# Start-up loads of x and the first norm gain split into smaller pieces, with the first norm's row products reordered to match the transposes

A Trainium2 kernel in raw Bass, reviewed for correctness before it was run.

## The reference

~~~python
import jax, jax.numpy as jnp
from jax import lax
import numpy as np
D_MODEL = 2048
BATCH = 1
SEQ = 256
DEPTH = 2
N_MIXERS = 2
GRID_W = 64
NORM_EPS = 1e-6
MLSTM_HEADS = 4
MLSTM_V_DIM = D_MODEL // MLSTM_HEADS
MLSTM_QK_DIM = MLSTM_V_DIM // 2
MLSTM_CHUNK = 128
MLSTM_F_BIAS_LO = 3.0
MLSTM_F_BIAS_HI = 6.0
MLSTM_IN = 2 * MLSTM_HEADS * MLSTM_QK_DIM + 2 * MLSTM_HEADS * MLSTM_V_DIM + 4 * MLSTM_HEADS
ATTN_HEAD_DIM = 128
ATTN_Q_HEADS = D_MODEL // ATTN_HEAD_DIM
ATTN_KV_HEADS = 4
ATTN_GROUPS = ATTN_Q_HEADS // ATTN_KV_HEADS
ATTN_Q_BLOCK = 128
ROPE_THETA = 10000.0
ATTN_IN = (ATTN_Q_HEADS + 2 * ATTN_KV_HEADS) * ATTN_HEAD_DIM
PEER_HEADS = 8
PEER_N_KEYS = 128
PEER_EXPERTS = PEER_N_KEYS ** 2
PEER_TOPK = 16
PEER_QUERY_DIM = 256
PEER_HALF = PEER_QUERY_DIM // 2
PEER_TOKEN_BLOCK = 128
PEER_V_SCALE = PEER_HEADS ** -0.5
kernel_name = "hybrid_mlstm_axialgqa_peer_encoder"
def rms_norm(x, g):
    xf = x.astype(jnp.float32)
    y = xf * lax.rsqrt(jnp.mean(xf * xf, axis=-1, keepdims=True) + NORM_EPS)
    return (y * g.astype(jnp.float32)).astype(x.dtype)
def mlstm_chunkwise(q, k, v, ig, fg):
    B, H, S, dk = q.shape
    dv = v.shape[-1]
    L = MLSTM_CHUNK
    nc = S // L
    def chunks(a):
        return jnp.moveaxis(a.reshape(B, H, nc, L, *a.shape[3:]), 2, 0)
    lower = jnp.tril(jnp.ones((L, L), dtype=bool))
    def step(carry, inp):
        C, n, m = carry
        q_, k_, v_, i_, f_ = inp
        b = jnp.cumsum(jax.nn.log_sigmoid(f_), axis=-1)
        log_d = jnp.where(lower, b[..., :, None] - b[..., None, :] + i_[..., None, :], -jnp.inf)
        m_inter = b + m[..., None]
        m_t = jnp.maximum(m_inter, jnp.max(log_d, axis=-1))
        dmat = jnp.exp(log_d - m_t[..., None])
        inter = jnp.exp(m_inter - m_t)
        s = jnp.einsum('bhtd,bhsd->bhts', q_, k_) * dmat
        num = jnp.einsum('bhts,bhsv->bhtv', s, v_) + inter[..., None] * jnp.einsum('bhvd,bhtd->bhtv', C, q_)
        den = jnp.sum(s, axis=-1) + inter * jnp.einsum('bhd,bhtd->bht', n, q_)
        h = num / jnp.maximum(jnp.abs(den), jnp.exp(-m_t))[..., None]
        b_last = b[..., -1]
        log_w = b_last[..., None] - b + i_
        m_new = jnp.maximum(b_last + m, jnp.max(log_w, axis=-1))
        w = jnp.exp(log_w - m_new[..., None])
        decay = jnp.exp(b_last + m - m_new)
        C = decay[..., None, None] * C + jnp.einsum('bhs,bhsv,bhsd->bhvd', w, v_, k_)
        n = decay[..., None] * n + jnp.einsum('bhs,bhsd->bhd', w, k_)
        return (C, n, m_new), h
    init = (jnp.zeros((B, H, dv, dk), jnp.float32),
            jnp.zeros((B, H, dk), jnp.float32),
            jnp.zeros((B, H), jnp.float32))
    _, h = lax.scan(step, init, (chunks(q), chunks(k), chunks(v), chunks(ig), chunks(fg)))
    return jnp.moveaxis(h, 0, 2).reshape(B, H, S, dv)
def mlstm_mixer(xn, w_in, gate_bias, head_norm, w_out):
    B, S, _ = xn.shape
    H = MLSTM_HEADS
    nqk = H * MLSTM_QK_DIM
    nv = H * MLSTM_V_DIM
    proj = xn @ w_in
    q, k, v, o, gates = jnp.split(proj, [nqk, 2 * nqk, 2 * nqk + nv, 2 * nqk + 2 * nv], axis=-1)
    def heads(a, d):
        return a.reshape(B, S, H, d).transpose(0, 2, 1, 3).astype(jnp.float32)
    q = heads(q, MLSTM_QK_DIM) * (MLSTM_QK_DIM ** -0.5)
    k = heads(k, MLSTM_QK_DIM)
    v = heads(v, MLSTM_V_DIM)
    g = (gates.reshape(B, S, 4, H).astype(jnp.float32) + gate_bias.astype(jnp.float32)).transpose(2, 0, 3, 1)
    h_fwd = mlstm_chunkwise(q, k, v, g[0], g[1])
    flip = lambda a: jnp.flip(a, axis=2)
    h_bwd = flip(mlstm_chunkwise(flip(q), flip(k), flip(v), flip(g[2]), flip(g[3])))
    h = h_fwd + h_bwd
    h = h * lax.rsqrt(jnp.mean(h * h, axis=-1, keepdims=True) + NORM_EPS) * head_norm.astype(jnp.float32)[None, :, None, :]
    h = h.transpose(0, 2, 1, 3).reshape(B, S, nv) * jax.nn.sigmoid(o.astype(jnp.float32))
    return h.astype(xn.dtype) @ w_out
def axial_rope(S):
    rows = S // GRID_W
    row = jnp.repeat(jnp.arange(rows, dtype=jnp.float32), GRID_W)
    col = jnp.tile(jnp.arange(GRID_W, dtype=jnp.float32), rows)
    n_freq = ATTN_HEAD_DIM // 4
    freqs = ROPE_THETA ** (-jnp.arange(n_freq, dtype=jnp.float32) / n_freq)
    ang = jnp.concatenate([row[:, None] * freqs, col[:, None] * freqs], axis=-1)
    return jnp.cos(ang), jnp.sin(ang)
def apply_rope(x, cos, sin):
    xp = x.reshape(*x.shape[:-1], -1, 2)
    x1, x2 = xp[..., 0], xp[..., 1]
    c = cos[None, :, None, :]
    s = sin[None, :, None, :]
    return jnp.stack([x1 * c - x2 * s, x1 * s + x2 * c], axis=-1).reshape(x.shape)
def attn_mixer(xn, w_in, q_norm, k_norm, w_out):
    B, S, _ = xn.shape
    nq = ATTN_Q_HEADS * ATTN_HEAD_DIM
    nkv = ATTN_KV_HEADS * ATTN_HEAD_DIM
    proj = xn @ w_in
    q, k, v = jnp.split(proj, [nq, nq + nkv], axis=-1)
    cos, sin = axial_rope(S)
    q = apply_rope(rms_norm(q.reshape(B, S, ATTN_Q_HEADS, ATTN_HEAD_DIM), q_norm).astype(jnp.float32), cos, sin)
    k = apply_rope(rms_norm(k.reshape(B, S, ATTN_KV_HEADS, ATTN_HEAD_DIM), k_norm).astype(jnp.float32), cos, sin)
    q = (q * (ATTN_HEAD_DIM ** -0.5)).astype(xn.dtype)
    k = k.astype(xn.dtype)
    v = v.reshape(B, S, ATTN_KV_HEADS, ATTN_HEAD_DIM)
    nb = S // ATTN_Q_BLOCK
    qb = jnp.moveaxis(q.reshape(B, nb, ATTN_Q_BLOCK, ATTN_KV_HEADS, ATTN_GROUPS, ATTN_HEAD_DIM), 1, 0)
    def block(q_blk):
        s = jnp.einsum('bqkgd,bskd->bkgqs', q_blk, k, preferred_element_type=jnp.float32)
        p = jax.nn.softmax(s, axis=-1).astype(v.dtype)
        return jnp.einsum('bkgqs,bskd->bqkgd', p, v)
    o = lax.map(block, qb)
    o = jnp.moveaxis(o, 0, 1).reshape(B, S, nq)
    return o @ w_out
def peer(xn, wq, k1, k2, u, v):
    B, S, D = xn.shape
    q = (xn @ wq).reshape(B, S, PEER_HEADS, 2, PEER_HALF)
    s1 = jnp.einsum('bshd,nd->bshn', q[..., 0, :], k1, preferred_element_type=jnp.float32)
    s2 = jnp.einsum('bshd,nd->bshn', q[..., 1, :], k2, preferred_element_type=jnp.float32)
    t1, i1 = lax.top_k(s1, PEER_TOPK)
    t2, i2 = lax.top_k(s2, PEER_TOPK)
    cand_s = (t1[..., :, None] + t2[..., None, :]).reshape(B, S, PEER_HEADS, PEER_TOPK * PEER_TOPK)
    cand_i = (i1[..., :, None] * PEER_N_KEYS + i2[..., None, :]).reshape(B, S, PEER_HEADS, PEER_TOPK * PEER_TOPK)
    top_s, pos = lax.top_k(cand_s, PEER_TOPK)
    idx = jnp.take_along_axis(cand_i, pos, axis=-1)
    gate = jax.nn.softmax(top_s, axis=-1)
    nblk = (B * S) // PEER_TOKEN_BLOCK
    E = PEER_HEADS * PEER_TOPK
    xb = xn.reshape(nblk, PEER_TOKEN_BLOCK, D)
    ib = idx.reshape(nblk, PEER_TOKEN_BLOCK, E)
    gb = gate.reshape(nblk, PEER_TOKEN_BLOCK, E)
    def block(args):
        x_blk, i_blk, g_blk = args
        act = jax.nn.gelu(jnp.einsum('td,ted->te', x_blk, u[i_blk], preferred_element_type=jnp.float32))
        return jnp.einsum('te,ted->td', (g_blk * act).astype(v.dtype), v[i_blk])
    return lax.map(block, (xb, ib, gb)).reshape(B, S, D)
def setup_inputs(seed: int = 0) -> dict:
    key = jax.random.key(seed)
    ks = jax.random.split(key, 17)
    n_a = (DEPTH + N_MIXERS - 1) // N_MIXERS
    n_b = DEPTH // N_MIXERS
    f32 = jnp.float32
    nrm = lambda k, shape, scale: jax.random.normal(k, shape, f32) * scale
    gain = lambda k, shape: 1.0 + 0.05 * jax.random.normal(k, shape, f32)
    nq = ATTN_Q_HEADS * ATTN_HEAD_DIM
    f_bias = jnp.linspace(MLSTM_F_BIAS_LO, MLSTM_F_BIAS_HI, MLSTM_HEADS, dtype=f32)
    base = jnp.array([0.0, 1.0, 0.0, 1.0], f32)[:, None] * f_bias[None, :]
    return {
        'x': nrm(ks[0], (BATCH, SEQ, D_MODEL), 1.0),
        'ln_mix': gain(ks[1], (DEPTH, D_MODEL)),
        'ln_ffn': gain(ks[2], (DEPTH, D_MODEL)),
        'mlstm_w_in': nrm(ks[3], (n_a, D_MODEL, MLSTM_IN), D_MODEL ** -0.5),
        'mlstm_gate_bias': base[None] + nrm(ks[4], (n_a, 4, MLSTM_HEADS), 0.1),
        'mlstm_head_norm': gain(ks[5], (n_a, MLSTM_HEADS, MLSTM_V_DIM)),
        'mlstm_w_out': nrm(ks[6], (n_a, MLSTM_HEADS * MLSTM_V_DIM, D_MODEL), (MLSTM_HEADS * MLSTM_V_DIM) ** -0.5),
        'attn_w_in': nrm(ks[7], (n_b, D_MODEL, ATTN_IN), D_MODEL ** -0.5),
        'attn_q_norm': gain(ks[8], (n_b, ATTN_HEAD_DIM)),
        'attn_k_norm': gain(ks[9], (n_b, ATTN_HEAD_DIM)),
        'attn_w_out': nrm(ks[10], (n_b, nq, D_MODEL), nq ** -0.5),
        'peer_wq': nrm(ks[11], (DEPTH, D_MODEL, PEER_HEADS * PEER_QUERY_DIM), D_MODEL ** -0.5),
        'peer_k1': nrm(ks[12], (DEPTH, PEER_N_KEYS, PEER_HALF), PEER_HALF ** -0.5),
        'peer_k2': nrm(ks[13], (DEPTH, PEER_N_KEYS, PEER_HALF), PEER_HALF ** -0.5),
        'peer_u': nrm(ks[14], (DEPTH, PEER_EXPERTS, D_MODEL), D_MODEL ** -0.5),
        'peer_v': nrm(ks[15], (DEPTH, PEER_EXPERTS, D_MODEL), PEER_V_SCALE),
    }
def reference(x, ln_mix, ln_ffn, mlstm_w_in, mlstm_gate_bias, mlstm_head_norm, mlstm_w_out,
              attn_w_in, attn_q_norm, attn_k_norm, attn_w_out,
              peer_wq, peer_k1, peer_k2, peer_u, peer_v):
    for layer in range(DEPTH):
        j = layer // N_MIXERS
        h = rms_norm(x, ln_mix[layer])
        if layer % N_MIXERS == 0:
            x = x + mlstm_mixer(h, mlstm_w_in[j], mlstm_gate_bias[j], mlstm_head_norm[j], mlstm_w_out[j])
        else:
            x = x + attn_mixer(h, attn_w_in[j], attn_q_norm[j], attn_k_norm[j], attn_w_out[j])
        h = rms_norm(x, ln_ffn[layer])
        x = x + peer(h, peer_wq[layer], peer_k1[layer], peer_k2[layer], peer_u[layer], peer_v[layer])
    return x
_drawn_inputs = setup_inputs
def setup_inputs(seed=0):
    import zlib
    import numpy as np
    out = dict(_drawn_inputs(seed))
    spreads = {}
    factors = {'attn_q_norm': 4.857, 'attn_k_norm': 4.643}
    for name, (base, spread) in spreads.items():
        noise = np.random.default_rng([zlib.crc32(name.encode()), seed]).standard_normal(out[name].shape)
        drawn = base * np.exp(spread * noise) if base else spread * noise
        out[name] = __import__('jax').numpy.asarray(drawn.astype(out[name].dtype))
    for name, factor in factors.items():
        out[name] = (out[name] * factor).astype(out[name].dtype)
    return out
~~~

## The kernel before

This version passed the check below.

Parts that the change does not touch are left out, as marked.

~~~python
import concourse.bass as bass
from concourse import mybir
from contextlib import ExitStack
import numpy as np
F32 = mybir.dt.float32
F32R = mybir.dt.float32r
U32 = mybir.dt.uint32
ALU = mybir.AluOpType
ACT = mybir.ActivationFunctionType
AX = mybir.AxisListType
P = 128
GRID_W = 64
EPS = 1e-6
ROPE_THETA = 10000.0
MASKED = -1e30
GELU_C = float(np.sqrt(2.0 / np.pi))
GELU_A = 0.044715
C_ID, C_IOTA, C_POW = 0, 128, 144
C_COS = C_POW + 8
C_SIN = C_COS + 256
C_GELU = C_SIN + 128
C_KEPT = C_GELU + 8
M_TRI, M_ONES, M_MASK = 0, 256, 384
M_SEL = M_MASK + 4 * 256
M_ALL = M_SEL + 8 * 128
C_TRI, C_ONES, C_MASK, C_SEL = (C_KEPT + m for m in (M_TRI, M_ONES, M_MASK, M_SEL))
C_ALL = C_KEPT + M_ALL
# ... lines 28 to 64 left out
def trunk_kernel(nc, consts, x, ln_mix, ln_ffn, m_w_in, m_gate_bias, m_head_norm, m_w_out,
                 a_w_in, a_q_norm, a_k_norm, a_w_out, wq, k1T, k2T, uv_tab, out):
    D = x.shape[-1]
    KT = D // P
    NB = x.shape[1] // P
    T = NB * P
    M_HEADS, M_V = m_head_norm.shape[1:]
    M_QK = M_V // 2
    NQK, NV = M_HEADS * M_QK, M_HEADS * M_V
    DH = a_q_norm.shape[-1]
    A_HEADS = a_w_out.shape[1] // DH
    A_KV = (a_w_in.shape[2] // DH - A_HEADS) // 2
    HEADS = wq.shape[1]
    TOPK = 16
    CH = 512
    QK = KT // 4
    SLOT = QK * CH
    NUV = NDIAG = 6
    RING = 2 * NUV
    UNITS = NB * HEADS
    assert SLOT == D and NB == 2 and T == 256 and M_V == CH and DH == P
    with ExitStack() as ctx:
        def sb(name, cols, dt=F32, rows=P):
            return ctx.enter_context(nc.sbuf_tensor(name, [rows, cols], dt))
        placed = {}
        def sb_placed(name, cols):
            placed[name] = -(-nc.sbuf_base // 32) * 32
            return sb(name, cols)
        def parts_in(name, cols, host, at=0):
            return nc.alloc_sbuf_tensor_at(name, [P, cols], F32R, offset=placed[host] + 4 * at)
        def sem(name):
            return ctx.enter_context(nc.semaphore(name))
# ... lines 97 to 102 left out
        wq_more = sb_placed("wq_more", 2 * D)
        gain = sb("gain", D)
        bias = sb("bias", 16)
        small = sb("small", 40)
# ... lines 107 to 113 left out
        gelu_c = const[:, C_GELU:C_GELU + 1]
        xb = [x_sb[:, b * D:(b + 1) * D] for b in range(NB)]
        ring = [ring_sb[:, s * SLOT:(s + 1) * SLOT] for s in range(RING)]
        w_parts = parts_in("w_parts", 8 * SLOT, "ring_sb")
        w_lo_of = [w_parts[:, 2 * j * SLOT:(2 * j + 1) * SLOT] for j in range(4)]
# ... lines 119 to 123 left out
        w_gate_hi, w_gate_lo = (w_gate_parts[:, i * KT * 16:(i + 1) * KT * 16] for i in range(2))
        gatesT = ring[10][0:16, 0:T]
        xn = [arena[:, b * D:(b + 1) * D] for b in range(NB)]
        yT = arena[:, 2 * D:4 * D].rearrange("p (k t) -> p k t", t=T)
        ssq, ms, rstd = small[:, 0:2], small[:, 8:10], small[:, 16:18]
        ssq4 = small[:, 24:32]
        EXPERTS = uv_tab.shape[1]
        uv_rows = uv_tab.rearrange("l e d -> (l e) d")
        uv_halves = uv_tab.rearrange("l e (h d) -> (l e h) d", h=2)
        banks = [ctx.enter_context(nc.psum_tensor(f"bank{i}", [P, CH], F32)) for i in range(8)]
        acc, trb, mis = banks[0:4], banks[4:6], banks[6:8]
        consts_in, shared_in, gain_in = sem("consts_in"), sem("shared_in"), sem("gain_in")
        x_in = [sem("x_in0"), sem("x_in1")]
        keys_in, wg_in, qkg_in = sem("keys_in"), sem("wg_in"), sem("qkg_in")
        dve_done, act_done = sem("dve_done"), sem("act_done")
        ssq_ready, ms_ready, rstd_ready, xn_ready = sem("ssq_ready"), sem("ms_ready"), sem("rstd_ready"), sem("xn_ready")
        tr_full = [sem("tr_full_act"), sem("tr_full_dve")]
        tr_out = [sem("tr_out_act"), sem("tr_out_dve")]
        tr_hi = sem("tr_hi")
        w_landed = [sem(f"w_landed{j}") for j in range(4)]
        w_hi = sem("w_hi")
        w_lo = [sem(f"w_lo{j}") for j in range(4)]
        w_used = sem("w_used")
        first_full = sem("first_full")
        acc_out = sem("acc_out")
        y_ready, ssq4_ready = sem("y_ready"), sem("ssq4_ready")
        first_y_ready = sem("first_y_ready")
        n2_half_ready = sem("n2_half_ready")
        x0_first_in, gain_first_in = sem("x0_first_in"), sem("gain_first_in")
        wg_hi, wg_lo, gT_full, gT_ready = sem("wg_hi"), sem("wg_lo"), sem("gT_full"), sem("gT_ready")
        gates_full, exp_in, exp_out, ls_ready, cum_full = (sem(n) for n in ("gates_full", "exp_in", "exp_out", "ls_ready", "cum_full"))
        a_ready, bc_full, bc_used = sem("a_ready"), sem("bc_full"), sem("bc_used")
        negm_ready, en_ready, decay_ready = sem("negm_ready"), sem("en_ready"), sem("decay_ready")
        s_full, s_used, p_ready = sem("s_full"), sem("s_used"), sem("p_ready")
        h_full, h_out, msh_ready, rh_ready, h_ready = (sem(n) for n in ("h_full", "h_out", "msh_ready", "rh_ready", "h_ready"))
        sq_ready, msq_ready, rq_ready, qk_ready = (sem(n) for n in ("sq_ready", "msq_ready", "rq_ready", "qk_ready"))
        as_full, amax_ready, ap_ready, an_ready, o_full, o_hi, o_out = (sem(n) for n in ("as_full", "amax_ready", "ap_ready", "an_ready", "o_full", "o_hi", "o_out"))
        wq_odd_landed = [sem("wq_odd_landed0"), sem("wq_odd_landed1")]
        wq_even_landed = [sem("wq_even_landed0"), sem("wq_even_landed1")]
        wq0_landed = [sem("wq0_landed0"), sem("wq0_landed1")]
        rq_full, rq_out, sc_full, sc_out = (sem(n) for n in ("rq_full", "rq_out", "sc_full", "sc_out"))
        top_ready, gexp_ready, idx_ready, idx_taken = (sem(n) for n in ("top_ready", "gexp_ready", "idx_ready", "idx_taken"))
        idx_first_ready = sem("idx_first_ready")
        uv_landed = [sem(f"uv_landed{s}") for s in range(NUV)]
        last_v_landed = sem("last_v_landed")
        dot_done = sem("dot_done")
        v_used = sem("v_used")
        keys_landed = [sem(f"keys_landed{j}") for j in range(4)]
        bank_done = sem("bank_done")
        gates_ready, diag_ready = sem("gates_ready"), sem("diag_ready")
        x_out, stored = sem("x_out"), sem("stored")
        mproj = arena[:, :].rearrange("p (b n) -> p b n", b=NB)
# ... lines 176 to 179 left out
        def m_D(u):
            return mproj[:, u // 8, (u % 8) * T:(u % 8 + 1) * T]
        m_PT = ring[11].rearrange("p (h s t) -> p h s t", h=M_HEADS, s=NB)
        g_sb, gf, ge, gd, gr, gz, gz2, gp = (sb(f"gate{i}", 32) for i in range(8))
        gls, ga, gB = sb("gls", 16), sb("ga", 16), sb("gB", 16)
        aT = keysT[0:8, 0:T]
        m_M, m_negM, m_nm, m_en, m_den, m_dn, m_rr = (sb(f"m_stat{i}", 16) for i in range(7))
        h_ssq, h_ms, h_r = sb("h_ssq", 8), sb("h_ms", 8), sb("h_r", 8)
        h_junk = ring[10][:, 0:CH]
        h_bank = [acc[0], acc[1], mis[0], mis[1]]
        H_ORDER = [(b, h) for b in range(NB) for h in range(M_HEADS - 1)] + [(b, M_HEADS - 1) for b in range(NB)]
# ... lines 191 to 199 left out
        a_gcos, a_gsin = ([[shared[:, m * 512 + (2 * i + b) * P:m * 512 + (2 * i + b + 1) * P] for b in range(NB)]
                           for i in range(2)] for m in range(2))
        a_kT = ring[10][:, 0:A_KV * T].rearrange("p (k t) -> p k t", t=T)
        a_P = [ring[11][:, i * 512:(i + 1) * 512].rearrange("p (b s) -> p b s", b=NB) for i in range(2)]
        a_PT = [ring[11][:, 1024 + i * 512:1024 + (i + 1) * 512].rearrange("p (s t) -> p s t", s=NB) for i in range(2)]
        a_mx, a_nmx, a_sum, a_rs = (sb(f"a_stat{i}", 4) for i in range(4))
        q_ssq, q_ms, q_r = sb("q_ssq", 8), sb("q_ms", 8), sb("q_r", 40)
# ... lines 207 to 213 left out
        taken = [0]
        def tile(cols, dt=F32):
            taken[0] += cols
            assert taken[0] <= M_ALL
            t = shared[:, taken[0] - cols:taken[0]]
            return t.bitcast(dt) if dt is not F32 else t
        q_T, onehot = tile(2 * 2 * P), tile(512)
# ... lines 221 to 232 left out
        uv_slot = [ring_sb[:, 2 * i * SLOT:(2 * i + 2) * SLOT] for i in range(NUV)]
        u_slot, v_slot = ring[0::2], ring[1::2]
        LAYER_TILES = UNITS * TOPK
        def slot_of(gu, k):
# ... lines 237 to 240 left out
        FIRST_QUERY_SLOT = 5
        wq0_slot = [ring[2 * FIRST_QUERY_SLOT + i].rearrange("p (k n) -> p k n", n=2 * P) for i in range(2)]
        GR = {}
        n_groups = 0
# ... lines 245 to 257 left out
        def wait_groups(eng, first, n):
            for par in range(2):
                last = max((g for g in range(first, first + n) if g % 2 == par), default=None)
                if last is not None:
                    eng.wait_ge(tr_out[par], last // 2 + 1)
        def copy_group(eng, copy, g, dst, cols=512, rows=P):
            eng.wait_ge(tr_full[g % 2], g // 2 + 1)
            src = trb[g % 2][0:rows, 0:cols]
            if len(dst.shape) == 3:
                src = src.rearrange("p (k t) -> p k t", t=dst.shape[2])
            copy(dst, src).then_inc(tr_out[g % 2], 1)
        FIRST_ROWS = [(0, 0), (0, 1), (1, 0), (1, 1), (0, 2), (1, 2), (0, 3), (1, 3)]
        def norm_dst(g, of, name=None):
            b, q = FIRST_ROWS[g] if name == "n0" else (g // 4, g % 4)
            return of[:, 4 * q:4 * q + 4, b * P:(b + 1) * P]
        def y_group(l, c, b):
# ... lines 274 to 277 left out
        SPLIT = {name: 8 * i for i, name in enumerate(("n0", "h", "n2"))}
# ... lines 279 to 289 left out
        def w_raw(c, j):
            if isinstance(c, int) and c == 16:
                return arena[:, (2 + j) * D:(3 + j) * D]
            if isinstance(c, int) and c == 17 and j < 2:
                return ring[10 + j]
            return ring[2 * j]
        def hi_weights(act, c, quarters):
            for j in quarters:
# ... lines 298 to 327 left out
        W_CH = {"m_in": (0, 12), "m_out": (12, 4), "a_in": (16, 6), "a_out": (22, 4)}
        M_CHUNKS = 16
        ALL_CHUNKS = 26
        waits_passed = {"pool": sem("pool_waits_passed"), "dve": sem("dve_waits_passed")}
        def settle(eng):
            eng.sem_inc(waits_passed["pool" if eng is pool_engine[0] else "dve"], 1)
        pool_engine = [None]
        block = ctx.enter_context(nc.Block())
        @block.sync
        def _(sp):
            sp.dma_start(xb[0][:, 0:CH], x[0, 0:P, 0:CH]).then_inc(x0_first_in, 16)
            def load_quarter(w, columns, dst, j, landed=w_landed):
                sp.dma_start(dst.rearrange("p (k n) -> p k n", n=CH),
                             w[j * CH:(j + 1) * CH, columns].rearrange("(k p) n -> p k n", p=P)).then_inc(landed[j], 16)
            def load_chunks(w, first, n, column=0, skip=0):
                with sp.Fori(skip, n) as c:
                    for j in range(4):
                        sp.wait_ge(w_used, c * 4 + (4 * first + j + 1))
                        load_quarter(w, bass.ds(c * CH + column * CH, CH), ring[2 * j], j)
            def load_queries(l):
                keys = [k1T, k2T]
                for i in range(2):
                    if l:
                        sp.wait_ge(sc_out, HEADS + 1)
                    sp.dma_start(keysT[:, i * P:(i + 1) * P], keys[i][l]).then_inc(keys_in, 16)
                rows = wq.rearrange("l h p n -> (l h p) n")
                def load(h, slots, landed):
                    for i in range(2):
                        sp.dma_start(slots[i].rearrange("p k n -> p (k n)"),
                                     rows[bass.ds(h * P + l * HEADS * P, P), i * SLOT:(i + 1) * SLOT]).then_inc(landed[i], 16)
                load(0, wq0_slot, wq0_landed)
                for h in range(1, HEADS):
                    if h > 2:
                        sp.wait_ge(rq_full, h + l * (HEADS + 1))
                    if h % 2:
                        load(h, wq_odd, wq_odd_landed)
                    else:
                        load(h, wq_even, wq_even_landed)
            load_quarter(m_w_in[0], slice(0, CH), ring[0], 0)
            sp.dma_start(xb[0][:, CH:D], x[0, 0:P, CH:D]).then_inc(x_in[0], 16)
            sp.dma_start(gain[:, CH:D], ln_mix[0, CH:D].partition_broadcast(P)).then_inc(gain_in, 16)
            load_quarter(m_w_in[0], slice(0, CH), ring[2], 1)
            sp.dma_start(xb[1], x[0, P:2 * P, :]).then_inc(x_in[1], 16)
            for j in range(2, 4):
                load_quarter(m_w_in[0], slice(0, CH), ring[2 * j], j)
            load_chunks(m_w_in[0], *W_CH["m_in"], skip=1)
            load_chunks(m_w_out[0], *W_CH["m_out"])
            sp.wait_ge(h_ready, 8)
            load_queries(0)
            for i, g in enumerate((a_q_norm, a_k_norm)):
                sp.dma_start(qkgain[:, i * P:(i + 1) * P], g[0].partition_broadcast(P)).then_inc(qkg_in, 16)
            sp.wait_ge(rq_full, HEADS + 1)
            sp.wait_ge(v_used, NUV + LAYER_TILES - 10)
            for j in range(4):
                if j == 1:
                    sp.wait_ge(v_used, NUV + LAYER_TILES - 2)
                load_quarter(a_w_in[0], slice(4 * CH, 5 * CH), w_raw(16, j), j, keys_landed)
                sp.sem_inc(w_landed[j], 16)
            for j in range(2):
                load_quarter(a_w_in[0], slice(5 * CH, 6 * CH), w_raw(17, j), j)
            for j in range(2, 4):
                sp.wait_ge(w_used, 4 * 17 + j + 1)
                load_quarter(a_w_in[0], slice(5 * CH, 6 * CH), w_raw(17, j), j)
            load_chunks(a_w_in[0], W_CH["a_in"][0] + 2, 4)
            load_chunks(a_w_out[0], *W_CH["a_out"])
            sp.wait_ge(o_full, A_HEADS)
            load_queries(1)
            sp.wait_ge(x_out, 4 * (NB + 1))
            sp.dma_start(out[0, 0:P, :], xb[0]).then_inc(stored, 16)
            for n in range(4):
                sp.wait_ge(x_out, 4 * (NB + 1) + n + 1)
                sp.dma_start(out[0, P:2 * P, n * CH:(n + 1) * CH], xb[1][:, n * CH:(n + 1) * CH]).then_inc(stored, 16)
            sp.wait_ge(stored, 16 * 5)
        @block.gpsimd
        def _(pool):
            pool_engine[0] = pool
            minus_half = const[:, C_POW:C_POW + 8]
            def first_rows():
                for b in range(NB):
                    for q in range(4):
                        if (b, q) == (0, 0):
                            pool.wait_ge(x0_first_in, 16)
                            pool.wait_ge(gain_first_in, 16)
                        elif (b, q) == (0, 1):
                            pool.wait_ge(x_in[0], 16)
                            pool.wait_ge(gain_in, 16)
                        elif q == 0:
                            pool.wait_ge(x_in[1], 16)
                        cols = slice(q * CH, (q + 1) * CH)
                        nc.gpsimd.tensor_tensor(xn[b][:, cols], xb[b][:, cols], gain[:, cols],
                                                ALU.mult).then_inc(first_y_ready if q < 3 else xn_ready, 1)
            def rsqrt_of(out_, in_, n):
                return nc.gpsimd.tensor_tensor(out_, in_, minus_half[:, 0:n], ALU.pow)
            def norm(s, blocks=range(NB)):
                for b in blocks:
                    pool.wait_ge(ms_ready, 2 * s + b + 1)
                    rsqrt_of(rstd[:, b:b + 1], ms[:, b:b + 1], 1).then_inc(rstd_ready, 1)
            def gathers(l):
                quarters = 4 + 4 * (M_CHUNKS if l == 0 else ALL_CHUNKS)
                for u in range(UNITS):
                    gu, par = l * UNITS + u, u % 2
                    if u == 0:
                        pool.wait_ge(idx_first_ready, l + 1)
                    for k in range(TOPK):
                        if k == (8 if u == 0 else 0):
                            pool.wait_ge(idx_ready, gu + 1)
                            nc.gpsimd.tensor_copy(idx_cur[par][:, :], idx_next[:, :]).then_inc(idx_taken, 1)
                            pool.wait_ge(idx_taken, gu + 1)
                        rows_at = idx_first if u == 0 and k < 8 else idx_cur[par]
                        if u == 0 and k < 4:
                            pool.wait_ge(w_used, quarters - 3 + k)
                        if l == 0 and u == HEADS + 2 and k == 2:
                            norm(2, [0])
                        if u == 0 and k == FIRST_QUERY_SLOT:
                            norm(2 * l + 1, [1])
                            pool.wait_ge(rq_full, l * (HEADS + 1) + 2)
                        pool.wait_ge(v_used, gu * TOPK + (k + 1))
                        at = slot_of(gu, k)
                        if is_last(u, k):
                            for half, (dst, landed) in enumerate(((u_slot[at], uv_landed[at]), (v_slot[at], last_v_landed))):
                                nc.gpsimd.indirect_dma_start(
                                    out=dst, out_offset=None, in_=uv_halves,
                                    in_offset=bass.IndirectOffsetOnAxis(ap=idx_half[:, half:half + 1], axis=0),
                                ).then_inc(landed, 16)
                            continue
                        nc.gpsimd.indirect_dma_start(
                            out=uv_slot[at], out_offset=None, in_=uv_rows,
                            in_offset=bass.IndirectOffsetOnAxis(ap=rows_at[:, k:k + 1], axis=0),
                        ).then_inc(uv_landed[at], 16)
            first_rows()
            pool.wait_ge(consts_in, 16)
            norm(0)
            for b in range(NB):
                pool.wait_ge(msh_ready, b + 1)
                rsqrt_of(h_r[:, 4 * b:4 * b + 4], h_ms[:, 4 * b:4 * b + 4], 4).then_inc(rh_ready, 1)
            norm(1, [0])
            gathers(0)
            norm(2, [1])
            for n in range(5):
                pool.wait_ge(msq_ready, n + 1)
                rsqrt_of(q_r[:, 8 * n:8 * n + 8], q_ms[:, :], 8).then_inc(rq_ready, 1)
            norm(3, [0])
            gathers(1)
        @block.scalar
        def _(act):
            st = Steps(act, act_done)
            copy = nc.scalar.copy
            act.sem_inc(acc_out, 4)
            gains = [ln_mix[0], m_head_norm[0].rearrange("h v -> (h v)"), ln_ffn[0], ln_mix[1], ln_ffn[1]]
            def load_gain(i):
                act.dma_start(gain[:, :], gains[i].partition_broadcast(P)).then_inc(gain_in, 16)
            def square(s, b):
                if s == 0:
                    act.wait_ge(x_in[b], 16)
                    if b == 0:
                        act.wait_ge(x0_first_in, 16)
                else:
                    act.wait_ge(x_out, 4 * (NB * (s // 2 - 1) + b + 1))
                junk = arena[:, (4 + b) * D:(5 + b) * D] if s == 0 else xn[b]
                nc.scalar.activation(junk, xb[b], ACT.Square, accum_out=ssq[:, b:b + 1]).then_inc(ssq_ready, 1)
            def square_part(l, c, b):
                n = 8 * l + 2 * c + b
                act.wait_ge(acc_out, 4 + 2 * (M_CHUNKS if l == 0 else ALL_CHUNKS) - 8 + 2 * c + b + 1)
                if n:
                    act.wait_ge(ssq4_ready, n)
                nc.scalar.activation(sq_junk, xb[b][:, c * CH:(c + 1) * CH], ACT.Square,
                                     accum_out=ssq4[:, 4 * b + c:4 * b + c + 1]).then_inc(ssq4_ready, 1)
            def output_chunks(l, first):
                for c in range(3):
                    for b in range(NB):
                        square_part(l, c, b)
                    hi_weights(act, first + c + 1, [3])
                    if c < 2:
                        hi_weights(act, first + c + 2, [0])
                        copy_y(act, copy, l, c, 1)
                        hi_weights(act, first + c + 2, [1, 2])
            def split_ahead(c, quarters=3):
                hi_weights(act, c, [3])
                hi_weights(act, c + 1, range(quarters))
            def project_chunk(dst, pair, par, func=ACT.Copy, split=split_ahead):
                c = pair * 2 + par
                split(c)
                for b in range(NB):
                    if b == 0:
                        act.wait_ge(first_full, c + 1)
                    else:
                        act.wait_ge(w_used, c * 4 + 8)
                    nc.scalar.activation(dst[:, b, bass.ds(pair * (2 * CH) + par * CH, CH)],
                                         acc[2 * par + b][:, :], func, scale=rstd[:, b:b + 1]).then_inc(acc_out, 1)
            def project(dst, c0, c1, func=ACT.Copy):
                with act.Fori(c0 // 2, c1 // 2) as pair:
                    for par in range(2):
                        project_chunk(dst, pair, par, func)
            act.dma_start(gain[:, 0:CH], gains[0][0:CH].partition_broadcast(P)).then_inc(gain_first_in, 16)
            act.dma_start(const[:, :], consts[:, 0:C_KEPT]).then_inc(consts_in, 16)
            hi_groups(act, copy, "n0", [0])
# ... lines 524 to 526 left out
            act.dma_start(w_gate.rearrange("p (k n) -> p k n", n=16),
                          m_w_in[0, :, 2 * NQK + 2 * NV:].rearrange("(k p) n -> p k n", p=P)).then_inc(wg_in, 16)
            act.dma_start(bias[:, :], m_gate_bias[0].rearrange("t h -> (t h)").partition_broadcast(P)).then_inc(wg_in, 16)
            hi_groups(act, copy, "n0", [2, 3])
            hi_weights(act, 0, [2])
# ... lines 532 to 537 left out
            copy(w_gate_hi[:, :], w_gate).then_inc(wg_hi, 1)
            act.wait_ge(xn_ready, 2)
            load_gain(1)
            act.dma_start(shared[:, 0:M_ALL], consts[:, C_KEPT:C_ALL]).then_inc(shared_in, 16)
# ... lines 542 to 549 left out
            def split_among_copies(c):
                hi_weights(act, c, [3])
                for q in range(3):
# ... lines 553 to 555 left out
                    if c == 5 and q == 0:
                        copy_group(act, copy, GR["a"], aT, cols=T, rows=8)
            assert GR["qk"] % 2 == 0 and GR["a"] % 2 == 0
            project_chunk(mproj, 2, 0, split=split_among_copies)
# ... lines 560 to 595 left out
            def peer(l):
                def router_query(h, blocks=slice(0, NB)):
                    n = h + (l * (HEADS + 1) + 1) if blocks != slice(0, 1) else l * (HEADS + 1)
                    lo, hi = blocks.start, blocks.stop
                    act.wait_ge(rq_full, n + 1)
                    q_t = [t.rearrange("p (s t) -> p s t", s=2)[:, :, lo * P:hi * P] for t in (q_T[:, :], mis[0][:, :])]
                    nc.scalar.copy(*q_t).then_inc(rq_out, 1)
                def router_scores(h, blocks=slice(0, NB)):
                    n = h + (l * (HEADS + 1) + 1) if blocks != slice(0, 1) else l * (HEADS + 1)
                    lo, hi = blocks.start, blocks.stop
                    act.wait_ge(sc_full, n + 1)
# ... lines 607 to 616 left out
                def unit(u):
                    gu = l * UNITS + u
                    head, (query_copy_at, _, scores_copy_at) = scored_head(u), scored_at(u)
                    for k in range(TOPK):
# ... lines 621 to 643 left out
                        if (u, k) == (0, 0):
                            router_scores(0, slice(1, 2))
                        if head is not None and k == query_copy_at:
                            router_query(head)
# ... lines 648 to 653 left out
                def results(b):
                    for n in range(4):
                        if n < 3:
                            act.wait_ge(bank_done, 3 * (NB * l + b) + n + 1)
                        else:
                            act.wait_ge(v_used, NUV + (l * UNITS + (b + 1) * HEADS) * TOPK)
                        nc.scalar.copy(xb[b][:, n * CH:(n + 1) * CH], acc[n][:, :]).then_inc(x_out, 1)
                base = l * UNITS
                square_part(l, 3, 0)
                router_query(0, slice(0, 1))
                router_scores(0, slice(0, 1))
                copy_y(act, copy, l, 2, 1)
                gate_exp(base)
                square_part(l, 3, 1)
                copy_y(act, copy, l, 3, 1)
                router_query(0, slice(1, 2))
                if l == 0:
                    act.wait_ge(y_ready, 8)
# ... lines 672 to 683 left out
            hi_groups(act, copy, "n2", range(4, 8))
            act.wait_ge(xn_ready, 6)
            load_gain(4)
            def square_heads(c, n):
                if n:
                    act.wait_ge(msq_ready, n)
                for b in range(NB):
                    if b == 0:
                        act.wait_ge(first_full, c + 1)
                    else:
                        act.wait_ge(w_used, 4 + 4 * c + 4)
                    nc.scalar.activation(a_sq[:, b * CH:(b + 1) * CH], acc[2 * (c % 2) + b][:, :],
                                         ACT.Square).then_inc(sq_ready, 1)
            def copy_queries(c):
# ... lines 698 to 755 left out
                if h == 8:
                    copy_queries(3)
            hi_weights(act, 23, range(3))
            output_chunks(1, 22)
            peer(1)
        @block.tensor
        def _(pe):
            mm, tp = nc.tensor.matmul, nc.tensor.transpose
            pe.sem_inc(w_used, 4)
            pe.sem_inc(v_used, NUV)
            pe.wait_ge(consts_in, 16)
            def transposed_group(name, src, g, q=None):
                at = GR[name] + g
                if q is None:
                    q = g % 4
                wait_bank(pe, at)
                for i in range(4):
                    f = 4 * q + i
                    last = tp(trb[at % 2][:, i * P:(i + 1) * P], src[:, f * P:(f + 1) * P], ident)
                last.then_inc(tr_full[at % 2], 1)
            def first_rows(groups):
                for g in groups:
                    b, q = FIRST_ROWS[g]
                    if q < 3:
                        pe.wait_ge(first_y_ready, 3 * b + q + 1)
                    else:
                        pe.wait_ge(xn_ready, b + 1)
                    transposed_group("n0", xn[b], g, q)
            def project(first, end, within=None, after=None, opening=None):
                rows_lo = attn_lo if first == 16 else actT_lo
                def quarter(c, par, b, j, between=None):
                    if j == 0:
                        pe.wait_ge(acc_out, c * 2 + (b + 1))
                    if b == 0:
                        pe.wait_ge(w_lo[j], c + 1)
                    for k in range(QK):
                        x_hi, x_lo = (t[:, QK * j + k, b * P:(b + 1) * P] for t in (actT_hi, rows_lo))
                        w_hi_k, w_lo_k = (t[j][:, k * CH:(k + 1) * CH] for t in (w_hi_of, w_lo_of))
                        for i, (xp, wp) in enumerate(((x_hi, w_hi_k), (x_hi, w_lo_k), (x_lo, w_hi_k))):
                            last = mm(acc[2 * par + b][:, :], xp, wp, start=(j == 0 and k == 0 and i == 0),
                                      stop=(j == 3 and k == QK - 1 and i == 2), skip_group_check=True)
                        if between is not None:
                            between(k)
                    if b == 1:
                        last.then_inc(w_used, 1)
                    elif j == 3:
                        last.then_inc(first_full, 1)
                def by_quarters(c, par):
                    for j in range(4):
# ... lines 805 to 817 left out
                if after is not None:
                    for c in range(first, stop):
                        by_quarters(c, c % 2)
                elif first < stop:
                    with pe.Fori(first // 2, stop // 2) as pair:
                        for par in range(2):
# ... lines 824 to 827 left out
            ROUTER_PARTS = [(side, half) for side in range(2) for half in range(2)]
# ... lines 829 to 850 left out
            def y_transposes(l, c, b):
# ... lines 852 to 854 left out
                for i in range(4):
                    f = 4 * c + i
                    last = tp(trb[at % 2][:, i * P:(i + 1) * P], xn[b][:, f * P:(f + 1) * P], ident)
                last.then_inc(tr_full[at % 2], 1)
            def router_scores(l, h, blocks=(0, 1)):
# ... lines 860 to 873 left out
            def last_chunk(l):
                def within(b, j):
                    if (b, j) == (0, 1):
                        y_transposes(l, 2, 0)
                    elif (b, j) == (0, 2):
                        first_router(l, 0, (0, 1))
                    elif (b, j) == (0, 3):
                        first_router(l, 0, (2,))
                        y_transposes(l, 3, 0)
                        first_router(l, 0, (3,))
                        pe.wait_ge(keys_in, 32 * (l + 1))
                        router_scores(l, 0, (0,))
                    elif (b, j) == (1, 0):
                        y_transposes(l, 2, 1)
                return within
            def first_chunk(quarter):
                rows_behind = {1: {0: 2, 2: 3}, 2: {0: 4}, 3: {0: 5}, 4: {0: 6}, 5: {0: 7}}
                first_rows((0, 1))
                for i, (b, j) in enumerate(FIRST_ROWS):
                    def between(k):
                        if k in rows_behind.get(i, {}):
# ... lines 895 to 899 left out
            for k in range(KT):
                parts = ((w_gate_hi, actT_hi), (w_gate_lo, actT_hi), (w_gate_hi, actT_lo))
                for i, (wp, xp) in enumerate(parts):
                    last = mm(mis[0][0:16, 0:T], wp[:, k * 16:(k + 1) * 16], xp[:, k, :],
                              start=(k == 0 and i == 0), stop=(k == KT - 1 and i == 2))
# ... lines 905 to 1011 left out
            def peer(l):
# ... lines 1013 to 1016 left out
                def unit(u):
                    gu = l * UNITS + u
                    for k in range(TOPK):
# ... lines 1020 to 1035 left out
                        if gu == UNITS - 2 and 10 <= k < 14:
                            pe.wait_ge(xn_ready, 5)
                            transposed_group("n2", xn[0], k - 10)
                base = l * UNITS
# ... lines 1040 to 1111 left out
            def keys_first(quarter):
# ... lines 1113 to 1122 left out
                pe.wait_ge(x_out, 4 * NB)
                pe.wait_ge(xn_ready, 6)
                wait_groups(pe, GR["n2"] + 4, 1)
                quarter(1, 0)
# ... lines 1127 to 1162 left out
        def _(dve):
# ... lines 1164 to 1170 left out
            def norm_rows(s, b, gain_no):
                dve.wait_ge(rstd_ready, 2 * s + b + 1)
                dve.wait_ge(gain_in, 16 * (gain_no + 1))
                v.scalar_tensor_tensor(out=xn[b], in0=xb[b], scalar=rstd[:, b:b + 1], in1=gain[:, :],
                                       op0=ALU.mult, op1=ALU.mult).then_inc(xn_ready, 1)
            S = [scur[:, i * P:(i + 1) * P] for i in range(2)]
            R = [srep[:, i * P:(i + 1) * P] for i in range(2)]
# ... lines 1178 to 1285 left out
            def add_output(first, l, split=None):
                stage, gain_no = 2 * l + 1, 2 * l + 2
                def add_part(c, b):
# ... lines 1289 to 1292 left out
                    cols = slice(c * CH, (c + 1) * CH)
                    v.tensor_tensor(xb[b][:, cols], acc[2 * (c % 2) + b][:, :], xb[b][:, cols], ALU.add).then_inc(acc_out, 1)
                    dve.wait_ge(acc_out, 4 + 2 * (first + c) + b + 1)
                    v.tensor_tensor(xn[b][:, cols], xb[b][:, cols], gain[:, cols], ALU.mult).then_inc(y_ready, 1)
                def mean_square(b):
                    dve.wait_ge(ssq4_ready, 8 * l + 6 + b + 1)
                    need(did(v.tensor_reduce(ssq[:, b:b + 1], ssq4[:, 4 * b:4 * b + 4], AX.X, ALU.add)))
                    v.tensor_scalar(ms[:, b:b + 1], ssq[:, b:b + 1], 1.0 / D, EPS, ALU.mult, ALU.add).then_inc(ms_ready, 1)
                dve.wait_ge(gain_in, 16 * (gain_no + 1))
                for c in range(3):
                    for b in range(NB):
# ... lines 1304 to 1316 left out
            def scale_block(l, b):
                s = 2 * l + 1
                dve.wait_ge(rstd_ready, 2 * s + b + 1)
                if b:
                    wait_groups(dve, y_group(l, 3, b), 1)
                v.tensor_scalar(xn[b], xn[b], rstd[:, b:b + 1], None, ALU.mult).then_inc(xn_ready, 1)
            lo_groups(dve, "n0", [0])
            lo_weights(dve, 0, [0])
# ... lines 1325 to 1433 left out
            lo_weights(dve, 11, [2])
            dve.wait_ge(gain_in, 32)
            FIRST_HEADS = (M_HEADS - 1) * M_V
            dve.wait_ge(acc_out, 4 + 22)
# ... lines 1438 to 1481 left out
            def peer(l):
                def unit(u):
# ... lines 1484 to 1490 left out
                    if u % HEADS == 0:
                        dve.wait_ge(xn_ready, 2 * (2 * l + 1) + b + 1)
                    for k in range(TOPK):
                        expert(k)
# ... lines 1495 to 1550 left out
            HC = CH // DH
# ... lines 1552 to 1675 left out
_INS = ["x", "ln_mix", "ln_ffn", "mlstm_w_in", "mlstm_gate_bias", "mlstm_head_norm", "mlstm_w_out", "attn_w_in",
        "attn_q_norm", "attn_k_norm", "attn_w_out", "peer_wq", "peer_k1", "peer_k2", "peer_uv"]
def kernel(**inputs):
# ... lines 1679 to 1684 left out
    for name in ["consts"] + _INS:
# ... lines 1686 to 1699 left out
        args.append(nc.dram_tensor(f"in_{name}_dram", a.shape, _mybir.dt.from_np(a.dtype), kind="ExternalInput").ap())
    shape = _np.asarray(inputs["x"]).shape
    args.append(nc.dram_tensor("out_dram", shape, _mybir.dt.float32, kind="ExternalOutput").ap())
# ... lines 1703 to 1706 left out
~~~

## The change

The change aims to shorten the start of the first layer. The x rows and the first norm gain arrive in smaller DMAs interleaved with the first weight quarters, each piece with its own semaphore. GpSimd then forms the gain products in `FIRST_ROWS` order, the order in which TensorE transposes them. A transpose of block 1 therefore no longer waits for all of block 0, and `first_y_ready` becomes a plain count of finished groups.

~~~diff
--- before.py
+++ after.py
@@ -147,8 +147,9 @@
         first_full = sem("first_full")
         acc_out = sem("acc_out")
         y_ready, ssq4_ready = sem("y_ready"), sem("ssq4_ready")
         first_y_ready = sem("first_y_ready")
+        x0_second_in, gain_second_in, x1_half_in = sem("x0_second_in"), sem("gain_second_in"), sem("x1_half_in")
         n2_half_ready = sem("n2_half_ready")
         x0_first_in, gain_first_in = sem("x0_first_in"), sem("gain_first_in")
         wg_hi, wg_lo, gT_full, gT_ready = sem("wg_hi"), sem("wg_lo"), sem("gT_full"), sem("gT_ready")
         gates_full, exp_in, exp_out, ls_ready, cum_full = (sem(n) for n in ("gates_full", "exp_in", "exp_out", "ls_ready", "cum_full"))
@@ -363,14 +364,17 @@
                         load(h, wq_odd, wq_odd_landed)
                     else:
                         load(h, wq_even, wq_even_landed)
             load_quarter(m_w_in[0], slice(0, CH), ring[0], 0)
-            sp.dma_start(xb[0][:, CH:D], x[0, 0:P, CH:D]).then_inc(x_in[0], 16)
-            sp.dma_start(gain[:, CH:D], ln_mix[0, CH:D].partition_broadcast(P)).then_inc(gain_in, 16)
+            sp.dma_start(xb[0][:, CH:2 * CH], x[0, 0:P, CH:2 * CH]).then_inc(x0_second_in, 16)
+            sp.dma_start(gain[:, CH:2 * CH], ln_mix[0, CH:2 * CH].partition_broadcast(P)).then_inc(gain_second_in, 16)
             load_quarter(m_w_in[0], slice(0, CH), ring[2], 1)
-            sp.dma_start(xb[1], x[0, P:2 * P, :]).then_inc(x_in[1], 16)
-            for j in range(2, 4):
-                load_quarter(m_w_in[0], slice(0, CH), ring[2 * j], j)
+            sp.dma_start(xb[1][:, 0:2 * CH], x[0, P:2 * P, 0:2 * CH]).then_inc(x1_half_in, 16)
+            load_quarter(m_w_in[0], slice(0, CH), ring[4], 2)
+            sp.dma_start(xb[0][:, 2 * CH:D], x[0, 0:P, 2 * CH:D]).then_inc(x_in[0], 16)
+            sp.dma_start(gain[:, 2 * CH:D], ln_mix[0, 2 * CH:D].partition_broadcast(P)).then_inc(gain_in, 16)
+            sp.dma_start(xb[1][:, 2 * CH:D], x[0, P:2 * P, 2 * CH:D]).then_inc(x_in[1], 16)
+            load_quarter(m_w_in[0], slice(0, CH), ring[6], 3)
             load_chunks(m_w_in[0], *W_CH["m_in"], skip=1)
             load_chunks(m_w_out[0], *W_CH["m_out"])
             sp.wait_ge(h_ready, 8)
             load_queries(0)
@@ -402,21 +406,25 @@
         def _(pool):
             pool_engine[0] = pool
             minus_half = const[:, C_POW:C_POW + 8]
             def first_rows():
-                for b in range(NB):
-                    for q in range(4):
-                        if (b, q) == (0, 0):
-                            pool.wait_ge(x0_first_in, 16)
-                            pool.wait_ge(gain_first_in, 16)
-                        elif (b, q) == (0, 1):
-                            pool.wait_ge(x_in[0], 16)
-                            pool.wait_ge(gain_in, 16)
-                        elif q == 0:
-                            pool.wait_ge(x_in[1], 16)
-                        cols = slice(q * CH, (q + 1) * CH)
-                        nc.gpsimd.tensor_tensor(xn[b][:, cols], xb[b][:, cols], gain[:, cols],
-                                                ALU.mult).then_inc(first_y_ready if q < 3 else xn_ready, 1)
+                for i, (b, q) in enumerate(FIRST_ROWS):
+                    if i == 0:
+                        pool.wait_ge(x0_first_in, 16)
+                        pool.wait_ge(gain_first_in, 16)
+                    elif i == 1:
+                        pool.wait_ge(x0_second_in, 16)
+                        pool.wait_ge(gain_second_in, 16)
+                    elif i == 2:
+                        pool.wait_ge(x1_half_in, 16)
+                    elif i == 4:
+                        pool.wait_ge(x_in[0], 16)
+                        pool.wait_ge(gain_in, 16)
+                    elif i == 5:
+                        pool.wait_ge(x_in[1], 16)
+                    cols = slice(q * CH, (q + 1) * CH)
+                    nc.gpsimd.tensor_tensor(xn[b][:, cols], xb[b][:, cols], gain[:, cols],
+                                            ALU.mult).then_inc(first_y_ready if i < 6 else xn_ready, 1)
             def rsqrt_of(out_, in_, n):
                 return nc.gpsimd.tensor_tensor(out_, in_, minus_half[:, 0:n], ALU.pow)
             def norm(s, blocks=range(NB)):
                 for b in blocks:
@@ -480,8 +488,11 @@
                 if s == 0:
                     act.wait_ge(x_in[b], 16)
                     if b == 0:
                         act.wait_ge(x0_first_in, 16)
+                        act.wait_ge(x0_second_in, 16)
+                    else:
+                        act.wait_ge(x1_half_in, 16)
                 else:
                     act.wait_ge(x_out, 4 * (NB * (s // 2 - 1) + b + 1))
                 junk = arena[:, (4 + b) * D:(5 + b) * D] if s == 0 else xn[b]
                 nc.scalar.activation(junk, xb[b], ACT.Square, accum_out=ssq[:, b:b + 1]).then_inc(ssq_ready, 1)
@@ -776,9 +787,9 @@
             def first_rows(groups):
                 for g in groups:
                     b, q = FIRST_ROWS[g]
                     if q < 3:
-                        pe.wait_ge(first_y_ready, 3 * b + q + 1)
+                        pe.wait_ge(first_y_ready, g + 1)
                     else:
                         pe.wait_ge(xn_ready, b + 1)
                     transposed_group("n0", xn[b], g, q)
             def project(first, end, within=None, after=None, opening=None):
~~~

## The check

The check is the build for the chip, then a run in the instruction-level simulator with its race detector on. The run must end, and the outputs must be finite and agree with the reference within bounds. The ways it can end:

A. it passes
B. a data race: two accesses to the same memory (SBUF, PSUM or DRAM) that nothing orders, a PSUM bank conflict among them
C. a semaphore race: a wait that different increments can meet, or an increment or clear that is not ordered with a wait and can change what the wait sees
D. deadlock or hang: instructions wait on each other for ever, whether the build finds the cycle, the simulator stops, or the run times out
E. NaN or inf turns up in an output or on the way
F. wrong values: finite, but they differ from the reference by more than the check allows
G. a read of memory that was never written or still holds another tile's data, or an access out of bounds
H. the build refuses the kernel: no space, an operand or instruction that the hardware rules do not allow, or a check of the builder such as low-precision accumulation
I. the chip stops the program with an error

## The review, before the run

**Coverage of xb and gain.** With D = 2048 and CH = 512, `xb[0]` arrives as 0:512 (`x0_first_in`), 512:1024 (`x0_second_in`) and 1024:2048 (`x_in[0]`). `xb[1]` arrives as 0:1024 (`x1_half_in`) and 1024:2048 (`x_in[1]`). Gain arrives as 0:512, 512:1024 and 1024:2048. There is no gap and no overlap.

**GpSimd reads, trip by trip.**
- i=0 (0,0) waits for the first x and gain pieces.
- i=1 (0,1) waits for the second pieces.
- i=2 (1,0) waits for `x1_half_in`; gain 0:512 was awaited at i=0.
- i=3 (1,1) is covered by `x1_half_in` and the gain wait at i=1.
- i=4 (0,2) waits for `x_in[0]` and `gain_in`.
- i=5 (1,2) waits for `x_in[1]`; its gain columns were awaited at i=4.
- i=6 and i=7 need nothing new.

Every read is behind the DMA that wrote its bytes.

**first_y_ready and xn_ready.** GpSimd raises `first_y_ready` for `i < 6`, to a total of 6, then `xn_ready` for (0,3) and (1,3). Among `FIRST_ROWS`, exactly groups 0 to 5 have `q < 3`. TensorE's `pe.wait_ge(first_y_ready, g + 1)` therefore meets values 1 to 6 in producer order. Group 6 waits for `xn_ready` 1 and group 7 for 2. The old formula `3 * b + q + 1` would have been wrong with the new order, and it was replaced. `xn_ready` still totals 2 here, so later thresholds such as `xn_ready, 5` and `xn_ready, 6` keep their meaning.

**Square on ScalarE.** It reads a whole `xb[b]`. Block 0 now waits on `x_in[0]`, `x0_first_in` and `x0_second_in`; block 1 on `x_in[1]` and `x1_half_in`. All pieces are covered. The mean-square, rstd and later VectorE updates of `xb` inherit this order through `ssq_ready`, and also through the transposes and projection.

**Reuse of gain.** `load_gain(1)` overwrites all of `gain` after `act.wait_ge(xn_ready, 2)`. That value comes from the last GpSimd product, after all its gain reads and all three gain waits. Both the write-after-read and the write-after-write on 512:1024 are ordered.

**gain_in counts.** SP still gives 16 once. The next 16 come from `load_gain(1)`, which cannot issue before GpSimd has passed `gain_in >= 16`. No other increment can meet that wait, and `dve.wait_ge(gain_in, 32)` is unchanged. The three new semaphores have one increment of 16 each.

**Weight quarters.** Quarters 2 and 3 go to `ring[4]` and `ring[6]` with `w_landed[2]` and `w_landed[3]`, exactly what the removed loop gave. Each quarter is loaded once before `load_chunks(..., skip=1)`.

**Deadlock.** SP has no wait among these ten transfers, so they all issue. GpSimd production and TensorE consumption now run in the same group order. The bank order of `trb` and the ScalarE/VectorE copies does not change. Later arrival of `x_in[0]` only delays the square and GpSimd's products from i=4 on, with what waits for them.

**Reuse of xn.** `mproj` overlays `xn`. ScalarE writes it after `first_full`, raised at the seventh quarter (0,3). `rows_behind` places the last transpose, group 7, behind index 5, so it precedes that signal.

**Shapes and numerics.** The DMA slices match on both sides. The products are the same arithmetic in another order, so values do not change.

**Resources.** The visible semaphores number about 106 and become 109. The Trainium skill overview gives 256 per NeuronCore, though how many the builder hands out is not shown.

**Least trust.** The weakest point is a reader of `xb` or `gain` in the omitted lines that relied on `x_in` or `gain_in` alone to mean the whole tile. The stage-0 structure shows only the GpSimd product and the square reading `xb`, and both were updated.

Chances: A 92%, B 2%, C 1%, D 1%, E 0.5%, F 1%, G 0.5%, H 1.5%, I 0.5%.

Forecast: A

## The result

The version passed the check. It also gave the right result on a Trainium2 chip.

## Which parts matter

Each of these was run through the same check:

- the change without its part at lines 367 to 372 (from `sp.dma_start(xb[0][:, CH:D], x[0, 0:P, CH:D]).then_inc(x_in[0], 16)`) of the kernel before: deadlocked ("DeadlockException: Deadlock detected! / simulate(): machine quiescent with 27 timeline(s) still parked — deadlock: /   core 0 I-15695: parked on SemWait { wait: SyncWait { sync_type: semaphore, id: 118, ant_name: Some("tr_hi"), wait_mode: sem_ge_imm, wait_value: Some(2), wait_reg: None }, receive_overhead_ns: 7 }")
- the change without its part at lines 406 to 418 (from `for b in range(NB):`) of the kernel before: failed with a data race ("RaceCondition: Single-core race (core 0) / READ(arena) without proper synchronization with prior op WRITE(arena) which is Pool instruction #10, but this READ is only synchronized with Pool instructions through #8. / Prior Instruction I-323 :  PL TensorTensor wait:S[x_in1]>=16 out=[dt.float32@arena_set+2048:[[12288, 128], [1, 512]]] in=[dt.float32@x_sb_set+2048:[[4096, 128], [1, 512]], dt.float32@gain_set:[[2048, 128], [1, 512]]] op=AluOpType.mult  update:S[first_y_ready]++1")

## Why

The change passes because the pieces SP loads, the waits on them, the order in which GpSimd multiplies and the counts TensorE waits for agree with one another.

**Each piece has a load and a wait.** `xb[0]` arrives as columns 0:512, 512:1024 and 1024:2048, `xb[1]` as two halves, and `gain` in three pieces. In `first_rows` the second product waits with `pool.wait_ge(x0_second_in, 16)` and `pool.wait_ge(gain_second_in, 16)`. The third waits for `x1_half_in`, the fifth for `x_in[0]` and `gain_in`, the sixth for `x_in[1]`. The Trainium skill's page "DMA: Bandwidth & Descriptors" says that completion is not FIFO per issuing engine.

The first run shows that the SP part is needed. In code order, the waiter is the second trip of GpSimd's `first_rows`, at `x0_second_in`. The raising line, the SP transfer with `.then_inc(x0_second_in, 16)`, stands earlier in the text and was absent. So GpSimd never passes that wait, and the second product is never counted. TensorE cannot pass `first_y_ready` at 2, and work behind the second transposed group starves. The printed waiter, parked on `tr_hi` at 2, fits this chain. Its raise is in omitted lines, so that link is inferred.

**The count follows the producer's order.** GpSimd raises `first_y_ready` for `i < 6`, and the first six entries of `FIRST_ROWS` are exactly those with `q < 3`. TensorE waits for `g + 1` at group g, the count that product g gives.

The second run kept that wait and put back the old block-by-block loop. There the first three increments come from (0,0), (0,1) and (0,2). Group 2 is (1,0) and waits for 3, which (0,2) satisfies. In the old order (0,3) follows, raising `xn_ready`, and only then comes (1,0).

The tool names the unordered write as the product with output `arena_set+2048`, input `x_sb_set+2048` and input `gain_set` at offset 0, waiting for `x_in1`. With D = 2048 that is (1,0). It is Pool #10, and the read is ordered only through #8, which fits (0,2) two products earlier. The message does not name the reading engine; TensorE's transpose of group 2 is the reader that the counts predict.

**Later users of the same tiles.** `load_gain(1)` overwrites `gain` after `act.wait_ge(xn_ready, 2)`. That count comes with the last product, after every gain wait. `gain_in` still receives 16 from SP once, so `gain_in, 32` keeps its meaning. ScalarE's square reads all of `xb[b]` and now waits for every piece of it. The weight quarters use the same rings and semaphores as before.

**What is not settled.** Removing only ScalarE's added waits: not run. Restoring only the old TensorE formula: not run. By the numbers it would still be safe. Groups 2 and 3 would wait for 4 and 5, so group 4, the fifth product, would already be covered although its own wait is 3. The cost would be waiting one product longer than needed at groups 2 and 3.

In the second run GpSimd also read columns 512:1024 of block 0 behind `x_in[0]` and `gain_in` alone, and columns 0:512 of block 1 behind `x_in[1]` alone. The reported race is a different one.

## On a chip

The chip run gave the right result, but it does not show every order in which the smaller loads could finish. The Trainium skill's page "DMA: Bandwidth & Descriptors" says that DMAs from one engine need not complete in issue order; safety under other orders rests on the separate semaphores and waits in the code.

## The review in hindsight

The forecast was right. The deciding step was setting the six increments beside the six waits: TensorE's wait "meets values 1 to 6 in producer order", and groups 6 and 7 then wait for `xn_ready` 1 and 2. The run with the old GpSimd loop fails exactly where that pairing is broken.

One statement goes too far if it means unsafe: "The old formula `3 * b + q + 1` would have been wrong with the new order". It leaves out that TensorE passes the waits in sequence. With the old formula the waits would be 1, 2, 4, 5, 3, 6 against products 1 to 6. The only wait below its product number is the fifth, and TensorE has already passed 5 by then. By these numbers the old formula would have been late, not unsafe, though that was not run. The pairing that does fail is the reverse one, the new count with the old product order, and the review did not work that out. The forecast does not depend on the slip.

## What to carry to other kernels

When one counting semaphore covers several products, list the producer's order beside the consumer's waits and find which product gives each count. Renumbering the consumer without reordering the producer was unsafe here, as the race with the old loop shows. When a load is split under new semaphores, check that each new wait has a transfer that raises it, or the engine parks for ever. Check also that every reader of the whole tile is ordered after all pieces, since issue order alone does not order completion.
